# A change to a kernel

A Trainium2 kernel in raw Bass. Each change is traced through the code before it is run; then its result is given, and at the end why.

## The inputs

From the reference program:

~~~python
D_MODEL = 1024
BATCH = 1
SEQ = 256
DEPTH = 1
CHUNK = 64
N_META = 16
META_PAD = CHUNK - N_META
D_MIX = D_MODEL
GLA_HEADS = 4
GLA_VAL = D_MIX // 2
GLA_DV = GLA_VAL // GLA_HEADS
GLA_KEY = GLA_VAL // 2
GLA_DK = GLA_KEY // GLA_HEADS
GLA_GATE_RANK = 16
GLA_TAU = 16.0
SSD_INNER = D_MIX - GLA_VAL
SSD_HEADDIM = 64
SSD_HEADS = SSD_INNER // SSD_HEADDIM
SSD_GROUPS = 2
SSD_HEADS_PER_GROUP = SSD_HEADS // SSD_GROUPS
SSD_STATE = 128
SSD_CONV = 4
SSD_CONV_CH = SSD_INNER + 2 * SSD_GROUPS * SSD_STATE
IN_SPLITS = (GLA_KEY, GLA_KEY, GLA_VAL, GLA_VAL, GLA_GATE_RANK, SSD_INNER, SSD_CONV_CH, SSD_HEADS)
D_IN_PROJ = sum(IN_SPLITS)
N_EXPERTS = 32
TOP_K = 4
D_FF = D_MODEL
SWIGLU_LIMIT = 7.0
SWIGLU_ALPHA = 1.702
MOE_BLOCK = 256
DEEPNORM_ALPHA = (2.0 * DEPTH) ** 0.25
DEEPNORM_BETA = (8.0 * DEPTH) ** -0.25
LN_EPS = 1e-5
RMS_EPS = 1e-6
kernel_name = "hymba_gla_ssd_deepnorm_moe"
~~~

The reference program's inputs, by name, type and shape:

~~~text
x: float32 [1, 256, 1024]
meta_tokens: float32 [16, 1024]
ln_in_g: float32 [1024]
ln_in_b: float32 [1024]
w_in: float32 [1, 1024, 3096]
gla_w_a2: float32 [1, 16, 256]
gla_b_a: float32 [1, 256]
gla_norm_g: float32 [1, 512]
ssd_conv_w: float32 [1, 4, 1024]
ssd_conv_b: float32 [1, 1024]
ssd_dt_bias: float32 [1, 8]
ssd_a_log: float32 [1, 8]
ssd_d: float32 [1, 8]
ssd_norm_g: float32 [1, 512]
w_out: float32 [1, 1024, 1024]
ln1_g: float32 [1, 1024]
ln1_b: float32 [1, 1024]
router_w: float32 [1, 1024, 32]
router_b: float32 [1, 32]
moe_w_gate: float32 [1, 32, 1024, 1024]
moe_w_up: float32 [1, 32, 1024, 1024]
moe_b_gate: float32 [1, 32, 1024]
moe_b_up: float32 [1, 32, 1024]
moe_w_down: float32 [1, 32, 1024, 1024]
moe_b_down: float32 [1, 32, 1024]
ln2_g: float32 [1, 1024]
ln2_b: float32 [1, 1024]
~~~

## The kernel

This version passes the check below. Parts that the changes do not touch are left out, as marked.

~~~python
import concourse.bass as bass
from concourse import mybir
from contextlib import ExitStack
F32 = mybir.dt.float32
BF16 = mybir.dt.bfloat16
I32 = mybir.dt.int32
U32 = mybir.dt.uint32
ALU = mybir.AluOpType
ACT = mybir.ActivationFunctionType
AX_X = mybir.AxisListType.X
P = 128
D = 1024
KT = D // P
SEQ = 256
NT = SEQ // P
META = 16
TOK = META + SEQ
CHUNK = 64
NCH = SEQ // CHUNK
GKEY, GVAL, GH, GDK, GDV, GRANK = 256, 512, 4, 64, 128, 16
TAU = 16.0
SIN, SHD, SHEADS, SGRP, SST, NCONV = 512, 64, 8, 2, 128, 4
XBC = SIN + 2 * SGRP * SST
XC = XBC // P
NE, FF = 32, 1024
LIMIT, SALPHA = 7.0, 1.702
DN_ALPHA = 2.0 ** 0.25
LN_EPS, RMS_EPS = 1e-5, 1e-6
C_Q, C_K, C_V, C_OG, C_A1, C_Z = 0, 256, 512, 1024, 1536, 1552
C_XBC, C_DT = C_Z + SIN, C_Z + SIN + XBC
MH = (slice(0, META), slice(64, 64 + META))
MH1 = 64 + META
SR = 64 + GRANK + SHEADS
HK, HV = GKEY // 2, GVAL // 2
RING = 16
UW = 2048
UPE = 3 * D * FF // (P * UW)
UNROLL = 4
ROUNDS = NE // UNROLL
SPARE = 3
S_AT = (UNROLL - 1) * UPE
SL = 64
NJ = SEQ // SL
MAXX = NT * P * 4 // SL
W_ORDER = [C_XBC + 256 * i for i in range(4)] + [C_K, C_V, C_V + 256, C_Q, C_Z, C_Z + 256, C_OG, C_OG + 256]
U_XBC, U_K, U_V, U_Q, U_Z, U_OG, U_OUT = 0, 4, 5, 7, 8, 10, 12
def build(nc, x, meta, ln_in_g, ln_in_b, w_in, gla_w_a2, gla_b_a, gla_norm_g, ssd_conv_w, ssd_conv_b,
          ssd_dt_bias, ssd_a_log, ssd_d, ssd_norm_g, w_out, ln1_g, ln1_b, router_w, router_b,
          w_gate, w_up, b_gate, b_up, w_down, b_down, ln2_g, ln2_b, out):
    with ExitStack() as ctx:
        def sb(name, shape, dt=F32):
            return ctx.enter_context(nc.sbuf_tensor(name, shape, dt))
        def sem(name):
            return ctx.enter_context(nc.semaphore(name))
        ring = sb("ring", [P, RING, UW])
        arena = sb("arena", [P, 19392])
        bank = [ctx.enter_context(nc.psum_tensor(f"bank{i}", [P, 512], F32)) for i in range(8)]
        def cut(at, *shape, parts=P, dt=F32):
            n = 1
            for s in shape:
                n *= s
            words = n if dt in (F32, I32, U32) else n // 2
            v = arena[0:parts, at:at + words]
            if dt is not F32:
                v = v.bitcast(dt)
            if len(shape) == 2:
                v = v.rearrange("p (a b) -> p a b", a=shape[0])
            if len(shape) == 3:
                v = v.rearrange("p (a b c) -> p a b c", a=shape[0], b=shape[1])
            return v
        xh = cut(0, NT, D)
        metah = cut(2048, D, parts=META)
        k_m = cut(2048, GKEY // 2, parts=MH1)
        v_m = cut(2176, GVAL // 2, parts=MH1)
        la_m = cut(2432, GKEY // 2, parts=MH1)
        hT = cut(3072, KT, TOK)
        mixT = cut(3072, KT, SEQ)
        h1T = cut(3072, KT, SEQ)
        lnbc = cut(5248, 2, D)
        normg = cut(7296, D)
        v_t = cut(8320, NT, GVAL)
        og = cut(8320, NT, GVAL)
        k_t = cut(9344, NT, GKEY)
        tmp = cut(9856, NT, GKEY)
        z_t = cut(9344, NT, SIN)
        o_n = cut(10368, NT, GVAL)
        la = cut(10368, NT, GKEY)
        expD = cut(10880, GKEY // 2, parts=MH1)
        qT = cut(11136, 2, SEQ)
        cacc = cut(11648, 2, TOK)
        csig = cut(12192, 2, TOK)
        CT = cut(12736, SGRP, SEQ)
        xs = cut(13248, 3, SIN)
        y1 = cut(14784, NT, SIN)
        Bt = cut(15808, 3, SGRP * SST)
        Sg = cut(16576, NCH + 1, 2, GDV)
        prow = cut(16576, P, parts=72)
        w_a2e = cut(16704, GKEY, parts=SR)
        w_small = cut(16960, KT, 24)
        Ss = cut(17856, 3, SIN)
        sT = cut(17856, TOK, parts=SR)
        b_dn = cut(11648, D, parts=NE)
        rw = cut(12672, KT, NE)
        rb = cut(12928, NE)
        eid = cut(13100, NE)
        bparts = cut(13248, 2, FF, parts=96, dt=BF16)
        braw = cut(16576, 2, FF, parts=96)
        spare = [cut(at, 2, D) for at in (8320, 16576, 5248)]
        xT = cut(3072, 2, KT, SL)
        a_c = cut(4096, 512)
        s_c = cut(4608, 512)
        u_c = cut(11136, 512)
        hidT = cut(10368, 4, P)
        y_s = cut(14784, 512)
        GT = cut(15296, SEQ, parts=NE)
        selG = cut(7296, 2, NT, P)
        sel = cut(7808, 2, NT, SL)
        selGT = cut(15808, SEQ)
        oh = cut(16064, 2, SL, parts=96, dt=BF16)
        iota = cut(18624, NJ, P)
        tri_s = cut(12960, P)
        z2 = cut(11648, NT, D)
        logit = cut(2048, NT, NE)
        top8 = cut(2112, NT, 8)
        idx8 = cut(2128, NT, 8, dt=U32)
        idxf = cut(2144, NT, 4)
        onehot = cut(2160, NT, 4, NE)
        ghot = cut(2416, NT, 4, NE)
        mask = cut(2672, NT, NE)
        gate = cut(2736, NT, NE)
        posm = cut(2802, NT, NE)
        gate4 = cut(2868, NT, 8)
        flag = cut(8064, 3, NE, parts=1)
        rank = cut(8160, 3 * NE, parts=1)
        xcount = cut(8256, 1, parts=1, dt=I32)
        xlist2 = cut(8260, 2, MAXX, parts=1, dt=I32)
        xlist = xlist2[:, 0, :]
        flag_e = cut(9344, 3, NE, parts=1)
        flag_j = cut(9440, 3, NE, parts=1)
        xlf = cut(9536, 2, MAXX, parts=1)
        xscr = cut(9568, 3 * NE, parts=1)
        small = sb("small", [P, 336])
        o = [0]
        def sm(*shape):
            n = 1
            for s in shape:
                n *= s
            v = small[:, o[0]:o[0] + n]
            o[0] += n
            if len(shape) == 2:
                v = v.rearrange("p (a b) -> p a b", a=shape[0])
            return v
        stats = sm(2, 6)
        mv = sm(3, 2)
# ... lines 155 to 180 left out
        landed = [sem(f"landed{s}") for s in range(RING)]
        spare_in = sem("spare_in")
        unit_used = sem("unit_used")
        half_used = sem("half_used")
# ... lines 185 to 194 left out
        z_ps, z_sig, z_ok, og_ps, og_sig = sem("z_ps"), sem("z_sig"), sem("z_ok"), sem("og_ps"), sem("og_sig")
        y_mid, ssq, rms_in, rms, mix_y, o_ok, mix_o = sem("y_mid"), sem("ssq"), sem("rms_in"), sem("rms"), sem("mix_y"), sem("o_ok"), sem("mix_o")
        mixT_ps, mixT_act, mixT_dve, wout_ps = sem("mixT_ps"), sem("mixT_act"), sem("mixT_dve"), sem("wout_ps")
        var1, rstd1, h1_hat, h1_ok, h1T_ps, h1T_act, h1T_dve, logit_ps = (sem("var1"), sem("rstd1"), sem("h1_hat"), sem("h1_ok"), sem("h1T_ps"),
                                                                          sem("h1T_act"), sem("h1T_dve"), sem("logit_ps"))
        top_ok, gexp, mask_ok, pos_ps, GT_ps, GT_ok = sem("top_ok"), sem("gexp"), sem("mask_ok"), sem("pos_ps"), sem("GT_ps"), sem("GT_ok")
        iota_ok, residual_ok, bparts_ok, list_ok = sem("iota_ok"), sem("residual_ok"), sem("bparts_ok"), sem("list_ok")
        sel_ok, selG_ok, gath_ps, xT_ok, selT_ps, selGT_ok = sem("sel_ok"), sem("selG_ok"), sem("gath_ps"), sem("xT_ok"), sem("selT_ps"), sem("selGT_ok")
        g_ps, u_ps, a_ok, sig_ok, u_ok, as_ok, hid_ok = sem("g_ps"), sem("u_ps"), sem("a_ok"), sem("sig_ok"), sem("u_ok"), sem("as_ok"), sem("hid_ok")
        hidT_ps, hidT_ok, d_ps, yd_ok = sem("hidT_ps"), sem("hidT_ok"), sem("d_ps"), sem("yd_ok")
        scat = [sem(f"scat{t}") for t in range(NT)]
        var2, rstd2, fin = sem("var2"), sem("rstd2"), sem("fin")
        def linker(eng, s):
            n = [0]
            def link(ins):
                n[0] += 1
                ins.then_inc(s, 1)
                eng.wait_ge(s, n[0])
            return link
        def unit_src(e, u):
            m = (w_gate, w_up, w_down)[u // (UPE // 3)]
            q = u % (UPE // 3)
            return m[0, e].rearrange("(k p) n -> p k n", p=P)[:, 2 * q:2 * q + 2, :] if isinstance(e, int) else \
                m[0, bass.ds(e, 1)].rearrange("a (k p) n -> p (a k) n", p=P)[:, 2 * q:2 * q + 2, :]
        def slot(s):
            return ring[:, s, :].rearrange("p (k n) -> p k n", k=2)
        def ring_at(it, i):
            if isinstance(it, int) and it == ROUNDS - 1 and i >= S_AT:
                return None if i < S_AT + SPARE else i - SPARE
            return i
        block = ctx.enter_context(nc.Block())
        @block.sync
        def _(sp):
            for t in range(NT):
                sp.dma_start(xh[:, t, :], x[0, t * P:(t + 1) * P, :]).then_inc(x_in[t], 16)
            sp.dma_start(prow[0:8, :], ln_in_g.rearrange("(c p) -> c p", p=P)).then_inc(params_in, 16)
            sp.dma_start(prow[8:16, :], ln_in_b.rearrange("(c p) -> c p", p=P)).then_inc(params_in, 16)
            sp.dma_start(prow[16:48, :], ssd_conv_w[0].rearrange("j (c p) -> (j c) p", p=P)).then_inc(params_in, 16)
            sp.dma_start(prow[48:56, :], ssd_conv_b[0].rearrange("(c p) -> c p", p=P)).then_inc(params_in, 16)
            sp.dma_start(prow[56:64, :], ln1_g[0].rearrange("(c p) -> c p", p=P)).then_inc(params_in, 16)
            sp.dma_start(prow[64:72, :], ln1_b[0].rearrange("(c p) -> c p", p=P)).then_inc(params_in, 16)
            for n, c0 in enumerate(W_ORDER):
                sp.dma_start(ring[:, n, :].rearrange("p (k n) -> p k n", k=KT),
                             w_in[0, :, c0:c0 + 256].rearrange("(k p) n -> p k n", p=P)).then_inc(landed[n], 16)
                if n == 3:
                    sp.dma_start(w_small[:, :, 0:GRANK], w_in[0, :, C_A1:C_A1 + GRANK].rearrange("(k p) n -> p k n", p=P)).then_inc(small_in, 16)
                    sp.dma_start(w_small[:, :, GRANK:24], w_in[0, :, C_DT:C_DT + SHEADS].rearrange("(k p) n -> p k n", p=P)).then_inc(small_in, 16)
                    sp.wait_ge(zeroed, 1)
                    sp.dma_start(w_a2e[0:GRANK, :], gla_w_a2[0]).then_inc(small_in, 16)
                    sp.dma_start(w_a2e[64:64 + GRANK, :], gla_w_a2[0]).then_inc(small_in, 16)
                    sp.dma_start(w_a2e[24:25, :], gla_b_a).then_inc(small_in, 16)
                    sp.dma_start(dtb, ssd_dt_bias.broadcast_to([P, SHEADS])).then_inc(small_in, 16)
                    sp.dma_start(alog, ssd_a_log.broadcast_to([P, SHEADS])).then_inc(small_in, 16)
                    sp.dma_start(dskip, ssd_d.broadcast_to([P, SHEADS])).then_inc(small_in, 16)
            sp.dma_start(lnbc[:, 0, :], ln_in_g.rearrange("(a n) -> a n", a=1).broadcast_to([P, D])).then_inc(lnin_in, 16)
            sp.dma_start(lnbc[:, 1, :], ln_in_b.rearrange("(a n) -> a n", a=1).broadcast_to([P, D])).then_inc(lnin_in, 16)
            sp.dma_start(normg[:, 0:GVAL], gla_norm_g.broadcast_to([P, GVAL])).then_inc(normg_in, 16)
            sp.dma_start(normg[:, GVAL:D], ssd_norm_g.broadcast_to([P, SIN])).then_inc(normg_in, 16)
            for n in range(4):
                sp.dma_start(ring[:, U_OUT + n, :].rearrange("p (k n) -> p k n", k=KT),
                             w_out[0, :, 256 * n:256 * n + 256].rearrange("(k p) n -> p k n", p=P)).then_inc(landed[U_OUT + n], 16)
            w_used = [(conv_ps, 2), (conv_ps, 4), (conv_ps, 6), (conv_ps, 8), (k_ps, 1), (v_ps, 3), (v_ps, 3), (q_ps, 1),
                      (half_used, 1), (z_ps, 2), (half_used, 2), (og_ps, 2), (wout_ps, 3), (wout_ps, 3), (wout_ps, 4), (wout_ps, 4)]
            def load_spare(q):
                sp.dma_start(spare[q], unit_src(NE - 1, q)).then_inc(spare_in, 16)
            def experts(it):
                first = isinstance(it, int) and it == 0
                for i in range(UPE * UNROLL):
                    at = ring_at(it, i)
                    if at is None:
                        continue
                    before = at - RING
                    if first and i == U_OUT:
                        sp.wait_ge(mixT_ps, 4)
                        load_spare(0)
                        sp.wait_ge(bparts_ok, 1)
                        load_spare(1)
                    if first and before < 0:
                        sp.wait_ge(*w_used[i])
                    else:
                        k, u = before // UPE, before % UPE
                        m, q = u // 4, u % 4
                        if q == 3:
                            sp.wait_ge((g_ps, u_ps, d_ps)[m], it * UNROLL + (k + 1))
                        else:
                            sp.wait_ge(unit_used, (it * UNROLL + k) * 9 + (3 * m + q + 1))
                    sp.dma_start(slot(at % RING), unit_src(it * UNROLL + i // UPE, i % UPE)).then_inc(landed[at % RING], 16)
                    if first and i == RING - 1:
                        sp.wait_ge(h1_ok, NT)
                        load_spare(2)
            experts(0)
            with sp.Fori(1, ROUNDS - 1) as it:
                experts(it)
            experts(ROUNDS - 1)
            sp.wait_ge(g_ps, NE)
            sp.dma_start(lnbc[:, 0, :], ln2_g.broadcast_to([P, D])).then_inc(ln2_in, 16)
            sp.dma_start(lnbc[:, 1, :], ln2_b.broadcast_to([P, D])).then_inc(ln2_in, 16)
            sp.wait_ge(list_ok, 1)
            nx = sp.value_load(xcount[0:1, 0:1], min_val=0, max_val=MAXX)
            with sp.If(nx > 0):
                sp.wait_ge(list_ok, 2)
                with sp.Fori(0, nx) as i:
                    sp.wait_ge(d_ps, i + NE)
                    e = sp.value_load(xlist[0:1, bass.ds(i, 1)], min_val=0, max_val=NE - 1)
                    for u in range(UPE):
                        sp.dma_start(slot(u), unit_src(e, u)).then_inc(landed[u], 16)
            for t in range(NT):
                sp.wait_ge(fin, 2 * t + 1)
                sp.dma_start(out[0, t * P:(t + 1) * P, 0:512], z2[:, t, 0:512]).then_inc(out_done, 16)
        @block.gpsimd
        def _(pool):
            link = linker(pool, pool_step)
            link(nc.gpsimd.memset(ident[:, :], 0.0))
            nc.gpsimd.affine_select(out=ident[:, :], in_=ident[:, :], compare_op=ALU.not_equal, fill=1.0,
                                    base=0, pattern=[[-1, P]], channel_multiplier=1).then_inc(consts, 1)
            nc.gpsimd.memset(ones[:, :], 1.0).then_inc(consts, 1)
            link(nc.gpsimd.memset(tri[:, :], 1.0 / TAU))
            link(nc.gpsimd.affine_select(out=tri[:, :], in_=tri[:, :], compare_op=ALU.is_gt, fill=0.0,
                                         base=0, pattern=[[-1, P]], channel_multiplier=1))
            nc.gpsimd.memset(tri[CHUNK:P, 0:CHUNK], 0.0).then_inc(consts, 1)
            for c in range(XC):
                pool.wait_ge(csig_ok, c + 1)
                if c < 6:
                    dst, at = cacc[:, c % 2, :], slice(0, TOK)
                else:
                    dst, at = CT[:, c - 6, :], slice(META, TOK)
                nc.gpsimd.tensor_tensor(dst, cacc[:, c % 2, at], csig[:, c % 2, at], ALU.mult).then_inc(silu, 1)
# ... lines 322 to 335 left out
            pool.wait_ge(o_ps, 2)
            nc.gpsimd.iota(iota[:, :, :].rearrange("p j (h s) -> p j h s", h=2), [[SL, NJ], [0, 2], [1, SL]], base=0,
                           channel_multiplier=0, allow_small_or_imprecise_dtypes=True).then_inc(iota_ok, 1)
            link(nc.gpsimd.memset(eid, 0.0))
            for q in range(3):
                v = eid[NE * q:NE * (q + 1), 0:NE]
                link(nc.gpsimd.affine_select(out=v, in_=v, compare_op=ALU.not_equal, fill=1.0, base=0, pattern=[[-1, NE]],
                                             channel_multiplier=1))
# ... lines 344 to 356 left out
        def _(act):
            link = linker(act, act_step)
            act.dma_start(metah[:, :], meta).then_inc(meta_in, 16)
            def inv_sqrt(src, dst, wait_for, n, done):
                act.wait_ge(wait_for, n)
                link(nc.scalar.activation(dst, src, ACT.Ln))
                nc.scalar.activation(dst, dst, ACT.Exp, scale=-0.5).then_inc(done, 1)
            def mixT_evac(b, kt):
                nc.scalar.activation(mixT[:, kt:kt + 2, :].rearrange("p a n -> p (a n)"), b[:, :], ACT.Copy).then_inc(mixT_act, 1)
            inv_sqrt(vtmp, rstd, var_in, 1, rstd_in)
            act.wait_ge(pcol_ok, 1)
# ... lines 368 to 371 left out
            def c_evac(c):
                act.wait_ge(cT_ps, c + 1)
                b = bank[7] if c % 2 == 0 else bank[3]
                dst, at = (xs, c * P) if c < 4 else (Bt, (c - 4) * P)
                nc.scalar.activation(dst[:, 0:NT, at:at + P], b[:, 0:2 * P].rearrange("p (t n) -> p t n", t=NT), ACT.Copy)
                nc.scalar.activation(dst[0:META, 2, at:at + P], b[0:META, 2 * P:3 * P], ACT.Copy).then_inc(cT_ok, 1)
            for c in range(XC):
                act.wait_ge(conv, c + 1)
# ... lines 380 to 384 left out
            act.wait_ge(sT_ps, 1)
            nc.scalar.activation(sT[0:24, :], bank[0][0:24, 0:TOK], ACT.Copy)
            nc.scalar.activation(sT[64:SR, :], bank[0][64:SR, 0:TOK], ACT.Copy).then_inc(sT_ok, 1)
            act.wait_ge(dtx_ok, 1)
            act.wait_ge(small_in, 128)
# ... lines 390 to 418 left out
            for t in range(NT):
                act.wait_ge(v_ps, t + 1)
                nc.scalar.activation(v_t[:, t, :], bank[(5, 7)[t]][:, :], ACT.Copy).then_inc(v_ok, 1)
            act.wait_ge(v_ps, 3)
            for m in MH:
                ins = nc.scalar.activation(v_m[m, :], bank[3][m, 0:HV], ACT.Copy)
            ins.then_inc(v_ok, 1)
            act.wait_ge(q_ps, 1)
            nc.scalar.activation(qT[:, :, :].rearrange("p a n -> p (a n)"), bank[5][:, :], ACT.Copy, scale=GDK ** -0.5).then_inc(q_ok, 1)
            for t in range(NT):
                act.wait_ge(z_ps, t + 1)
# ... lines 430 to 462 left out
            def og_sigmoid(t):
                act.wait_ge(og_ps, t + 1)
                nc.scalar.activation(og[:, t, :], bank[(6, 7)[t]][:, :], ACT.Sigmoid).then_inc(og_sig, 1)
            og_sigmoid(0)
            og_sigmoid(1)
            act.wait_ge(mixT_ps, 1)
            mixT_evac(bank[0], 4)
            act.wait_ge(mixT_ps, 2)
            mixT_evac(bank[5], 6)
            act.wait_ge(mixT_ps, 3)
            mixT_evac(bank[6], 0)
            for t in range(NT):
                inv_sqrt(vtmp[:, t:t + 1], rstd[:, t:t + 1], var1, t + 1, rstd1)
                act.wait_ge(h1T_ps, 2 * t + 1)
                for kt in range(4):
                    nc.scalar.activation(h1T[:, kt, t * P:(t + 1) * P], bank[(0, 6)[t]][:, kt * P:(kt + 1) * P], ACT.Identity,
                                         bias=pcol[:, 64 + kt:65 + kt], scale=pcol[:, 56 + kt:57 + kt]).then_inc(h1T_act, 1)
            act.wait_ge(top_ok, 1)
            for t in range(NT):
                ins = nc.scalar.activation(gate4[:, t, 0:4], top8[:, t, 0:4], ACT.Exp, bias=gmax[:, t:t + 1])
            ins.then_inc(gexp, 1)
            act.wait_ge(GT_ps, 1)
            nc.scalar.activation(GT, bank[6][0:NE, 0:SEQ], ACT.Copy).then_inc(GT_ok, 1)
            def xT_evac(n, par, done):
                act.wait_ge(gath_ps, n + 1)
                if done is not None:
                    act.wait_ge(u_ps, done)
                nc.scalar.activation(xT[:, par, :, :].rearrange("p k s -> p (k s)"), bank[7][:, :], ACT.Copy).then_inc(xT_ok, 1)
            def tile(n, par, first, ahead):
                act.wait_ge(a_ok, n + 1)
                nc.scalar.activation(s_c, a_c, ACT.Sigmoid, scale=SALPHA).then_inc(sig_ok, 1)
                if ahead:
                    xT_evac(n + 1, 1 - par, None if first else n)
                act.wait_ge(selT_ps, n + 1)
                nc.scalar.activation(selGT, bank[6][:, 0:SEQ], ACT.Copy).then_inc(selGT_ok, 1)
                act.wait_ge(hidT_ps, n + 1)
                if not first:
                    act.wait_ge(d_ps, n)
                nc.scalar.activation(hidT[:, :, :].rearrange("p c n -> p (c n)"), bank[7][:, :], ACT.Copy).then_inc(hidT_ok, 1)
            xT_evac(0, 0, None)
            for k in range(UNROLL):
                tile(k, k % 2, k == 0, True)
            with act.Fori(1, ROUNDS - 1) as it:
                for k in range(UNROLL):
                    tile(it * UNROLL + k, k % 2, False, True)
            for k in range(UNROLL):
                tile(NE - UNROLL + k, k % 2, False, k < UNROLL - 1)
            act.wait_ge(list_ok, 1)
            nx = act.value_load(xcount[0:1, 0:1], min_val=0, max_val=MAXX)
            with act.If(nx > 0):
                with act.Fori(0, nx) as i:
                    xT_evac(i + NE, 0, i + NE)
                    tile(i + NE, 0, False, False)
            inv_sqrt(vtmp[:, 0:NT], rstd[:, 0:NT], var2, 1, rstd2)
            for t in range(NT):
# ... lines 518 to 521 left out
        def _(pe):
# ... lines 523 to 525 left out
            def keep_clock(b, n):
                for _ in range(n):
                    tr(b[:, 0:P], ident[:, :], ident[:, :])
            def wslot(n, kt, a=0, b=256):
                return ring[:, n, :].rearrange("p (k n) -> p k n", k=KT)[:, kt, a:b]
            pe.wait_ge(consts, 3)
            pe.wait_ge(params_in, 96)
# ... lines 533 to 535 left out
            for kt in range(KT):
                if kt >= 4:
                    pe.wait_ge(hT_act if kt % 2 == 0 else hT_dve, kt // 2 - 1)
                b = bank[kt % 4]
                tr(b[:, 0:META], metah[:, kt * P:(kt + 1) * P], ident[0:META, 0:META])
# ... lines 541 to 546 left out
            def c_transposes(c):
                b = bank[7] if c % 2 == 0 else bank[3]
                pe.wait_ge(silu, c + 1)
                if c == 0:
                    pe.wait_ge(pcol_ok, 1)
                if c >= 2:
                    pe.wait_ge(cT_ok, c - 1)
                src = cacc[:, c % 2, :]
                for t in range(NT):
                    tr(b[:, t * P:(t + 1) * P], src[:, META + t * P:META + (t + 1) * P], ident[:, :])
                tr(b[0:META, 2 * P:3 * P], src[:, 0:META], ident[:, :]).then_inc(cT_ps, 1)
# ... lines 558 to 573 left out
            def token_major(outs, n):
                for t in range(NT):
                    for kt in range(KT):
                        ins = mm(outs[t], hT[:, kt, META + t * P:META + (t + 1) * P], wslot(n, kt), start=kt == 0, stop=kt == KT - 1)
                return ins
            def meta_rows(dst, cols, slots):
                for kt in range(KT):
                    for m, (n, a) in zip(MH, slots):
                        ins = mm(dst[m, :], hT[:, kt, 0:META], wslot(n, kt, a, a + cols), start=kt == 0, stop=kt == KT - 1)
                return ins
            pe.wait_ge(landed[U_K], 16)
            pe.wait_ge(conv, 7)
# ... lines 586 to 633 left out
            def ssd_update(c):
                b = bank[ssd_banks[c]]
                for g in range(SGRP):
                    if c == 0:
                        k, w = Bt[0:META, 2, g * SST:(g + 1) * SST], xs[0:META, 2, g * 256:(g + 1) * 256]
                    else:
                        r = CHUNK * ((c - 1) % 2)
                        k, w = Bt[r:r + CHUNK, (c - 1) // 2, g * SST:(g + 1) * SST], xs[r:r + CHUNK, (c - 1) // 2, g * 256:(g + 1) * 256]
                    ins = mm(b[:, g * 256:(g + 1) * 256], k, w, start=True, stop=True)
                ins.then_inc(us_ps, 1)
# ... lines 644 to 648 left out
            for i in range(2):
                for kt in range(KT):
                    ins = mm(bank[5][:, i * SEQ:(i + 1) * SEQ], wslot(U_Q, kt, i * P, (i + 1) * P), hT[:, kt, META:TOK],
                             start=kt == 0, stop=kt == KT - 1)
            ins.then_inc(q_ps, 1)
            pe.wait_ge(v_ok, 3)
            def gla_update(c):
                b, at = (bank[7], 0) if c == 0 else (bank[3] if c % 2 else bank[2], ((c - 1) // 2) * 256)
                for h in range(GH):
                    if c == 0 and h == 2:
                        link(ins)
                    dst = b[64 * (h % 2):64 * (h % 2) + 64, at + (h // 2) * GDV:at + (h // 2 + 1) * GDV]
                    if c == 0:
                        m, i = MH[h // 2], h % 2
                        kk, vv = k_m[m, i * GDK:(i + 1) * GDK], v_m[m, i * GDV:(i + 1) * GDV]
                    else:
                        r = CHUNK * ((c - 1) % 2)
                        kk, vv = k_t[r:r + CHUNK, (c - 1) // 2, h * GDK:(h + 1) * GDK], v_t[r:r + CHUNK, (c - 1) // 2, h * GDV:(h + 1) * GDV]
                    ins = mm(dst, kk, vv, start=True, stop=True)
                return ins
            gla_update(0).then_inc(ug_ps, 1)
            for c in (1, 3):
# ... lines 671 to 690 left out
            def ssd_out(c):
                pe.wait_ge(Ss_ok, c + 1)
                r = CHUNK * ((c - 1) % 2)
                b = bank[(4, 1)[(c - 1) // 2]]
                for g in range(SGRP):
                    ins = mm(b[r:r + CHUNK, g * 256:(g + 1) * 256], CT[:, g, (c - 1) * CHUNK:c * CHUNK], Ss[:, c % 3, g * 256:(g + 1) * 256],
                             start=True, stop=True)
                ins.then_inc(y_ps, 1)
            pe.wait_ge(silu, XC)
            pe.wait_ge(Ss_ok, 3)
            def gla_out(hb):
                for c in range(1, NCH + 1):
                    r = CHUNK * ((c - 1) % 2)
                    t = (c - 1) // 2
                    for i in range(2):
                        q = qT[64 * hb:64 * hb + 64, i, (c - 1) * CHUNK:c * CHUNK]
                        ins = mm(bank[3 - hb][r:r + CHUNK, t * 256 + i * GDV:t * 256 + (i + 1) * GDV], q,
                                 Sg[64 * hb:64 * hb + 64, c, i, :], start=True, stop=True)
                ins.then_inc(o_ps, 1)
# ... lines 710 to 715 left out
            def mix_transposes(b, src, kts):
                for j, kt in enumerate(kts):
                    for t in range(NT):
                        at = (kt % 4) * P
                        ins = tr(b[:, j * SEQ + t * P:j * SEQ + (t + 1) * P], src[:, t, at:at + P], ident[:, :])
                ins.then_inc(mixT_ps, 1)
            for hf in range(2):
# ... lines 723 to 735 left out
            def out_part(t, kts, first):
                for nb in range(2):
                    b = bank[((1, 4), (2, 3))[t][nb]]
                    for kt in kts:
                        ins = mm(b[:, :], mixT[:, kt, t * P:(t + 1) * P],
                                 ring[:, U_OUT + 2 * nb:U_OUT + 2 * nb + 2, kt * 256:(kt + 1) * 256],
                                 start=first and kt == kts[0], stop=(not first) and kt == kts[-1], skip_group_check=True)
                    if not first:
                        ins.then_inc(wout_ps, 1)
# ... lines 745 to 756 left out
            for t in range(NT):
# ... lines 758 to 771 left out
                if t == 0:
                    keep_clock(bank[1], 18)
            ins.then_inc(logit_ps, 1)
            keep_clock(bank[1], 18)
            pe.wait_ge(mask_ok, 1)
# ... lines 777 to 787 left out
            def start_sums():
                pe.wait_ge(GT_ok, 1)
                for t in range(NT):
                    for h in range(2):
                        mm(bank[2 * t + h][:, :], GT[:, t * P:(t + 1) * P], b_dn[:, h * 512:(h + 1) * 512], start=True, stop=False,
                           skip_group_check=True)
            def add_residual():
                pe.wait_ge(residual_ok, 1)
                for t in range(NT):
                    for h in range(2):
                        mm(bank[2 * t + h][:, :], residual[:, :], xh[:, t, h * 512:(h + 1) * 512], start=False, stop=False,
                           skip_group_check=True)
            def gather(n, par):
                pe.wait_ge(sel_ok, n + 1)
                for kt in range(KT):
                    for t in range(NT):
                        ins = mm(bank[7][:, kt * SL:(kt + 1) * SL], xh[:, t, kt * P:(kt + 1) * P], sel[:, par, t, :], start=t == 0, stop=t == 1)
                ins.then_inc(gath_ps, 1)
            def scatter(n, t):
                pe.wait_ge(yd_ok, n + 1)
                for h in range(2):
                    ins = mm(bank[2 * t + h][:, :], selGT[h * SL:(h + 1) * SL, t * P:(t + 1) * P], y_s[h * SL:(h + 1) * SL, :],
                             start=False, stop=False, skip_group_check=True)
                ins.then_inc(scat[t], 1)
            def tile(n, par, first, unit_at, arrived, gathers, scatters):
                def hidden(m, b, free, done):
                    if not first:
                        pe.wait_ge(free, n)
                    for h in range(2):
                        mm(b[h * SL:(h + 1) * SL, :], oh[:, par, :], bparts[:, m, h * 512:(h + 1) * 512], start=True, stop=False)
                    for q in range(4):
                        arrived(4 * m + q)
                        for k in range(2):
                            kt = 2 * q + k
                            for h in range(2):
                                ins = mm(b[h * SL:(h + 1) * SL, :], xT[:, par, kt, :], unit_at(4 * m + q)[:, k, h * 512:(h + 1) * 512],
                                         start=False, stop=kt == KT - 1)
                        ins.then_inc(done if q == 3 else unit_used, 1)
                pe.wait_ge(selG_ok, n + 1)
                pe.wait_ge(xT_ok, n + 1)
                hidden(0, bank[4], a_ok, g_ps)
                if gathers:
                    gather(n + 1, 1 - par)
                if scatters:
                    scatter(n - 1, 0)
                hidden(1, bank[5], u_ok, u_ps)
                if scatters:
                    scatter(n - 1, 1)
                if first:
                    start_sums()
                for t in range(NT):
                    ins = tr(bank[6][:, t * P:(t + 1) * P], selG[:, par, t, :], ident[:, :])
                ins.then_inc(selT_ps, 1)
                if gathers:
                    pe.wait_ge(xT_ok, n + 2)
                pe.wait_ge(hid_ok, n + 1)
                for c in range(4):
                    ins = tr(bank[7][:, c * P:(c + 1) * P], u_c[:, c * P:(c + 1) * P], ident[:, :])
                ins.then_inc(hidT_ps, 1)
                pe.wait_ge(selGT_ok, n + 1)
                pe.wait_ge(hidT_ok, n + 1)
                for q in range(4):
                    arrived(8 + q)
                    for k in range(2):
                        kt = 2 * q + k
                        for h in range(2):
                            ins = mm(bank[6][h * SL:(h + 1) * SL, :], hidT[:, kt % 4, (kt // 4) * SL:(kt // 4 + 1) * SL],
                                     unit_at(8 + q)[:, k, h * 512:(h + 1) * 512], start=kt == 0, stop=kt == KT - 1)
                    ins.then_inc(d_ps if q == 3 else unit_used, 1)
            def experts(it):
                for k in range(UNROLL):
                    def unit_at(u):
                        at = ring_at(it, UPE * k + u)
                        return spare[u] if at is None else slot(at % RING)
                    def arrived(u):
                        at = ring_at(it, UPE * k + u)
                        if at is None:
                            pe.wait_ge(spare_in, 16 * SPARE)
                        else:
                            pe.wait_ge(landed[at % RING], it * (UPE * UNROLL // RING * 16) + (2 + at // RING) * 16)
                    n = it * UNROLL + k
                    first, last = (isinstance(n, int) and n == m for m in (0, NE - 1))
                    tile(n, k % 2, first, unit_at, arrived, not last, not first)
            pe.wait_ge(h1_ok, NT)
            gather(0, 0)
            pe.wait_ge(bparts_ok, 1)
            experts(0)
            with pe.Fori(1, ROUNDS - 1) as it:
                experts(it)
            add_residual()
            experts(ROUNDS - 1)
            for t in range(NT):
                scatter(NE - 1, t)
            pe.wait_ge(list_ok, 1)
            nx = pe.value_load(xcount[0:1, 0:1], min_val=0, max_val=MAXX)
            with pe.If(nx > 0):
                with pe.Fori(0, nx) as i:
                    gather(i + NE, 0)
                    def arrived(u):
                        uses = 1 + (NE * UPE - SPARE + RING - 1 - u) // RING
                        pe.wait_ge(landed[u], i * 16 + (uses + 1) * 16)
                    tile(i + NE, 0, False, slot, arrived, False, False)
# ... lines 890 to 892 left out
        def _(dve):
# ... lines 894 to 904 left out
            def refine(y, v, t):
                link(tt(t, y, y, ALU.mult))
                link(tt(t, t, v, ALU.mult))
                link(ts(t, t, -0.5, 1.5, ALU.mult, ALU.add))
                link(tt(y, y, t, ALU.mult))
            def moments(src, n, t):
                for i in range(2):
                    last = nc.vector.bn_stats(stats[0:n, i, :], src[:, i * 512:(i + 1) * 512])
                link(last)
                link(nc.vector.bn_aggr(mv[0:n, t, :], stats[0:n, :, :]))
# ... lines 915 to 918 left out
            moments(metah[:, :], META, 2)
            ts(vtmp, mv[:, :, 1], LN_EPS, None, ALU.add).then_inc(var_in, 1)
            dve.wait_ge(pcol_ps, 1)
            copy(pcol, bank[7][:, 0:72]).then_inc(pcol_ok, 1)
# ... lines 923 to 949 left out
            dve.wait_ge(dt_e, 1)
            link(ts(dt_c, dt_a, 1.0, None, ALU.add))
            link(ts(dt_w, dt_c, -1.0, None, ALU.add))
            link(tt(dt_w, dt_a, dt_w, ALU.subtract))
            link(nc.vector.reciprocal(dt_c, dt_c))
# ... lines 955 to 978 left out
            def ssd_scan(c):
                dve.wait_ge(us_ps, c + 1)
                if c == 0:
                    copy(Ss[:, 0, :], bank[1][:, :]).then_inc(Ss_ok, 1)
                    return
                dve.wait_ge(Ss_ok, c)
                if c == NCH:
                    dve.wait_ge(y_ps, 1)
                new = Ss[:, c % 3, :]
                link(tt(new.rearrange("p (h q) -> p h q", h=SHEADS), Ss[:, (c - 1) % 3, :].rearrange("p (h q) -> p h q", h=SHEADS),
                        decs[:, c - 1, :].unsqueeze(2).broadcast_to([P, SHEADS, SHD]), ALU.mult))
                tt(new, new, bank[ssd_banks[c]][:, :], ALU.add).then_inc(Ss_ok, 1)
# ... lines 991 to 994 left out
            for c in range(1, NCH + 1):
                dve.wait_ge(ug_ps, 2 if c % 2 else 3)
                dve.wait_ge(Sg_ok, c)
                b, at = bank[3] if c % 2 else bank[2], ((c - 1) // 2) * 256
                for i in range(2):
                    ins = stt(Sg[:, c, i, :], Sg[:, c - 1, i, :], decg[:, i * 4 + c - 1:i * 4 + c], b[:, at + i * GDV:at + (i + 1) * GDV],
# ... lines 1001 to 1045 left out
            def h1T_evac(t):
                dve.wait_ge(h1T_ps, 2 * t + 2)
                for j in range(4):
                    kt = 4 + j
                    ts(h1T[:, kt, t * P:(t + 1) * P], bank[(5, 7)[t]][:, j * P:(j + 1) * P], pcol[:, 56 + kt:57 + kt],
                       pcol[:, 64 + kt:65 + kt], ALU.mult, ALU.add).then_inc(h1T_dve, 1)
            dve.wait_ge(h_ok, NT)
            for t in range(NT):
# ... lines 1054 to 1059 left out
                link(nc.vector.bn_aggr(mv[:, t, :], stats[:, :, :]))
                ts(vtmp[:, t:t + 1], mv[:, t, 1:2], LN_EPS, None, ALU.add).then_inc(var1, 1)
                if t == 1:
                    h1T_evac(0)
# ... lines 1064 to 1068 left out
            dve.wait_ge(late_in, 48)
            dve.wait_ge(logit_ps, 1)
            link(tt(logit, bank[4][:, 0:NT * NE].rearrange("p (t e) -> p t e", t=NT), rb.unsqueeze(1).broadcast_to([P, NT, NE]), ALU.add))
            for t in range(NT):
                ins = nc.vector.max(top8[:, t, :], logit[:, t, :])
            link(ins)
            ts(gmax, top8[:, :, 0], -1.0, None, ALU.mult).then_inc(top_ok, 1)
            for t in range(NT):
                ins = nc.vector.max_index(idx8[:, t, :], top8[:, t, :], logit[:, t, :])
# ... lines 1078 to 1094 left out
            link(stt(posm[:, :, 0:NE], bank[5][:, 0:NT * NE].rearrange("p (t e) -> p t e", t=NT), 1.0, mask, ALU.add, ALU.mult))
            link(ts(posm[:, :, 0:NE], posm[:, :, 0:NE], -1.0, None, ALU.add))
            dve.wait_ge(mask_ok, 2)
            def select(done, e, par, j=0):
                if done is not None:
                    dve.wait_ge(gath_ps, done)
                    dve.wait_ge(u_ps, done)
                    dve.wait_ge(selT_ps, done)
                at = (slice(e, e + 1) if isinstance(e, int) else bass.ds(e, 1))
                jj = j if isinstance(j, int) else bass.ds(j, 1)
                slots = iota[:, jj, :] if isinstance(j, int) else iota[:, jj, :].rearrange("p a s -> p (a s)")
                for t in range(NT):
                    ins = ts(sel[:, par, t, :], slots[:, 0:SL], posm[:, t, at], None, ALU.is_equal)
                ins.then_inc(sel_ok, 1)
                for t in range(NT):
                    ts(selG[:, par, t, :], slots, posm[:, t, at], gate[:, t, at], ALU.is_equal, ALU.mult)
                ts(oh[:, par, :], ones[0:96, 0:SL], eid[0:96, at], None, ALU.mult).then_inc(selG_ok, 1)
            select(None, 0, 0)
            for j in range(1, NJ):
                ins = ts(flag[:, j - 1, :], bank[5][0:1, 2 * NE:3 * NE], float(SL * j), None, ALU.is_gt)
            link(ins)
            flagf = flag[:, :, :].rearrange("p j e -> p (j e)")
            link(nc.vector.tensor_tensor_scan(rank, flagf, ones[0:1, 0:3 * NE], 0.0, ALU.add, ALU.mult))
            copy(xcount, rank[:, 3 * NE - 1:3 * NE]).then_inc(list_ok, 1)
            def tile(n, par, first, after):
                if after is not None:
                    select(None if first else n, after, 1 - par)
                dve.wait_ge(g_ps, n + 1)
                ts(a_c, bank[4][:, :], LIMIT, None, ALU.min).then_inc(a_ok, 1)
                dve.wait_ge(u_ps, n + 1)
                if not first:
                    dve.wait_ge(hidT_ps, n)
                ts(u_c, bank[5][:, :], LIMIT, -LIMIT, ALU.min, ALU.max).then_inc(u_ok, 1)
                dve.wait_ge(sig_ok, n + 1)
                tt(a_c, a_c, s_c, ALU.mult).then_inc(as_ok, 1)
                dve.wait_ge(u_ok, n + 1)
                dve.wait_ge(as_ok, n + 1)
                stt(u_c, u_c, 1.0, a_c, ALU.add, ALU.mult).then_inc(hid_ok, 1)
                dve.wait_ge(d_ps, n + 1)
                if not first:
                    dve.wait_ge(scat[1], n)
                copy(y_s, bank[6][:, :]).then_inc(yd_ok, 1)
            for k in range(UNROLL):
                tile(k, k % 2, k == 0, k + 1)
            with dve.Fori(1, ROUNDS - 1) as it:
                for k in range(UNROLL):
                    tile(it * UNROLL + k, k % 2, False, it * UNROLL + (k + 1))
            for n in range(NE - UNROLL, NE):
                tile(n, n % 2, False, n + 1 if n < NE - 1 else None)
            nx = dve.value_load(xcount[0:1, 0:1], min_val=0, max_val=MAXX)
            with dve.If(nx > 0):
                dve.wait_ge(scat[1], NE)
                link_x = [0]
                def lx(ins):
                    link_x[0] += 1
                    ins.then_inc(xstep, 1)
                    dve.wait_ge(xstep, link_x[0])
                for j in range(1, NJ):
                    ts(flag_j[:, j - 1, :], flag[:, j - 1, :], float(j), None, ALU.mult)
                lx(tt(flag_e[:, :, :], flag[:, :, :], iota[0:1, 0, 0:NE].unsqueeze(1).broadcast_to([1, 3, NE]), ALU.mult))
                for i in range(MAXX):
# ... lines 1156 to 1166 left out
            for t in range(NT):
# ... lines 1168 to 1171 left out
                link(nc.vector.bn_aggr(mv[:, t, :], stats[:, :, :]))
            ts(vtmp[:, 0:NT], mv[:, 0:NT, 1], LN_EPS, None, ALU.add).then_inc(var2, 1)
            for t in range(NT):
                for h in range(2):
# ... lines 1176 to 1185 left out
_INS = ["x", "meta_tokens", "ln_in_g", "ln_in_b", "w_in", "gla_w_a2", "gla_b_a", "gla_norm_g", "ssd_conv_w", "ssd_conv_b",
        "ssd_dt_bias", "ssd_a_log", "ssd_d", "ssd_norm_g", "w_out", "ln1_g", "ln1_b", "router_w", "router_b",
        "moe_w_gate", "moe_w_up", "moe_b_gate", "moe_b_up", "moe_w_down", "moe_b_down", "ln2_g", "ln2_b"]
def kernel(**inputs):
# ... lines 1190 to 1194 left out
    for name in _INS:
        a = np.ascontiguousarray(inputs[name])
        arrays[f"in_{name}"] = a
        args.append(nc.dram_tensor(f"in_{name}", a.shape, mybir.dt.from_np(a.dtype), kind="ExternalInput").ap())
    args.append(nc.dram_tensor("out_h", (1, SEQ, D), F32, kind="ExternalOutput").ap())
# ... lines 1200 to 1202 left out
~~~

## The check

Each version is built for the chip and then run in the instruction-level simulator with its race detector on. The run must end, and the outputs must be finite and agree with the reference within bounds. A version can fail by a data race, a semaphore race, a deadlock, NaN or inf, wrong values, a read of memory that it has not written, or a refusal by the build. The simulator fills memory that was never written with NaN and refuses most reads of bytes that still belong to an earlier tile. The race detector takes semaphore waits and drains, with what follows from them, as order. Queue order serves between TensorE's matmuls and transposes, except in the row-tile case below; on another engine it does not order a compute instruction's write after an earlier compute instruction's read, whatever the distance. It also counts as data races, when nothing orders them, two engines on one PSUM bank and 32-partition quadrant, reads included; two matmuls from different row tiles of one tiling mode into one bank and quadrant; and two Pool instructions in which different Q7 cores both read or both write the same 16 partitions, the cores being counted from each operand's start partition. A wait on an engine's compute instruction covers its earlier compute instructions. Most reads of SBUF or PSUM bytes last written under another tensor's name are refused, padding included.

## Change 1, to the kernel above

~~~diff
--- before.py
+++ after.py
@@ -37,8 +37,7 @@
 UPE = 3 * D * FF // (P * UW)
 UNROLL = 4
 ROUNDS = NE // UNROLL
-SPARE = 3
-S_AT = (UNROLL - 1) * UPE
+SPARE = 4
 SL = 64
 NJ = SEQ // SL
 MAXX = NT * P * 4 // SL
@@ -102,21 +101,21 @@
         b_dn = cut(11648, D, parts=NE)
         rw = cut(12672, KT, NE)
         rb = cut(12928, NE)
-        eid = cut(13100, NE)
+        eid = cut(13184, NE)
         bparts = cut(13248, 2, FF, parts=96, dt=BF16)
         braw = cut(16576, 2, FF, parts=96)
-        spare = [cut(at, 2, D) for at in (8320, 16576, 5248)]
-        xT = cut(3072, 2, KT, SL)
-        a_c = cut(4096, 512)
-        s_c = cut(4608, 512)
+        spare = [cut(at, 2, D) for at in (8320, 16576, 3072, 5248)]
+        xT = [cut(at, KT, SL) for at in (2048, 12672)]
+        a_c = cut(14272, 512)
+        s_c = cut(15808, 512)
         u_c = cut(11136, 512)
         hidT = cut(10368, 4, P)
         y_s = cut(14784, 512)
         GT = cut(15296, SEQ, parts=NE)
         selG = cut(7296, 2, NT, P)
         sel = cut(7808, 2, NT, SL)
-        selGT = cut(15808, SEQ)
-        oh = cut(16064, 2, SL, parts=96, dt=BF16)
+        selGT = cut(10880, SEQ)
+        oh = cut(15552, 2, SL, parts=96, dt=BF16)
         iota = cut(18624, NJ, P)
         tri_s = cut(12960, P)
         z2 = cut(11648, NT, D)
@@ -219,8 +218,8 @@
         def slot(s):
             return ring[:, s, :].rearrange("p (k n) -> p k n", k=2)
         def ring_at(it, i):
-            if isinstance(it, int) and it == ROUNDS - 1 and i >= S_AT:
-                return None if i < S_AT + SPARE else i - SPARE
+            if isinstance(it, int) and it == ROUNDS - 1:
+                return None if i < SPARE else i - SPARE
             return i
         block = ctx.enter_context(nc.Block())
         @block.sync
@@ -256,7 +255,7 @@
             w_used = [(conv_ps, 2), (conv_ps, 4), (conv_ps, 6), (conv_ps, 8), (k_ps, 1), (v_ps, 3), (v_ps, 3), (q_ps, 1),
                       (half_used, 1), (z_ps, 2), (half_used, 2), (og_ps, 2), (wout_ps, 3), (wout_ps, 3), (wout_ps, 4), (wout_ps, 4)]
             def load_spare(q):
-                sp.dma_start(spare[q], unit_src(NE - 1, q)).then_inc(spare_in, 16)
+                sp.dma_start(spare[q], unit_src(NE - UNROLL, q)).then_inc(spare_in, 16)
             def experts(it):
                 first = isinstance(it, int) and it == 0
                 for i in range(UPE * UNROLL):
@@ -264,6 +263,8 @@
                     if at is None:
                         continue
                     before = at - RING
+                    if before >= 0:
+                        before += i - at
                     if first and i == U_OUT:
                         sp.wait_ge(mixT_ps, 4)
                         load_spare(0)
@@ -280,13 +281,15 @@
                             sp.wait_ge(unit_used, (it * UNROLL + k) * 9 + (3 * m + q + 1))
                     sp.dma_start(slot(at % RING), unit_src(it * UNROLL + i // UPE, i % UPE)).then_inc(landed[at % RING], 16)
                     if first and i == RING - 1:
+                        sp.wait_ge(logit_ps, 1)
+                        load_spare(2)
                         sp.wait_ge(h1_ok, NT)
-                        load_spare(2)
+                        load_spare(3)
             experts(0)
             with sp.Fori(1, ROUNDS - 1) as it:
                 experts(it)
             experts(ROUNDS - 1)
-            sp.wait_ge(g_ps, NE)
+            sp.wait_ge(g_ps, NE - UNROLL + 1)
             sp.dma_start(lnbc[:, 0, :], ln2_g.broadcast_to([P, D])).then_inc(ln2_in, 16)
             sp.dma_start(lnbc[:, 1, :], ln2_b.broadcast_to([P, D])).then_inc(ln2_in, 16)
             sp.wait_ge(list_ok, 1)
@@ -487,7 +490,7 @@
                 act.wait_ge(gath_ps, n + 1)
                 if done is not None:
                     act.wait_ge(u_ps, done)
-                nc.scalar.activation(xT[:, par, :, :].rearrange("p k s -> p (k s)"), bank[7][:, :], ACT.Copy).then_inc(xT_ok, 1)
+                nc.scalar.activation(xT[par][:, :, :].rearrange("p k s -> p (k s)"), bank[7][:, :], ACT.Copy).then_inc(xT_ok, 1)
             def tile(n, par, first, ahead):
                 act.wait_ge(a_ok, n + 1)
                 nc.scalar.activation(s_c, a_c, ACT.Sigmoid, scale=SALPHA).then_inc(sig_ok, 1)
@@ -820,7 +823,7 @@
                         for k in range(2):
                             kt = 2 * q + k
                             for h in range(2):
-                                ins = mm(b[h * SL:(h + 1) * SL, :], xT[:, par, kt, :], unit_at(4 * m + q)[:, k, h * 512:(h + 1) * 512],
+                                ins = mm(b[h * SL:(h + 1) * SL, :], xT[par][:, kt, :], unit_at(4 * m + q)[:, k, h * 512:(h + 1) * 512],
                                          start=False, stop=kt == KT - 1)
                         ins.then_inc(done if q == 3 else unit_used, 1)
                 pe.wait_ge(selG_ok, n + 1)
~~~

### Trace

1. Hunks in order.
 - Constants: `SPARE = 4`; `S_AT` is removed.
 - Layout: `eid`, `spare` (four regions), `xT` (now two regions), `a_c`, `s_c`, `selGT` and `oh` move in `arena`.
 - `ring_at`: round 7 skips units i = 0..3, then uses i - 4.
 - `load_spare`: the source becomes expert 28.
 - `experts` on SP: `before += i - at`; spare 2 waits for `logit_ps`, and spare 3 for `h1_ok`.
 - ln2 loads wait for `g_ps` 29.
 - `xT[par]` is indexed in the ACT evacuation and in the PE matmul.

2. Address map in words during the expert phase: xh 0..2048, xT[0] 2048..2560, mask 2672, gate 2736..2800, posm 2802..2866, spare[2] 3072..5120, spare[3] 5248..7296, selG 7296..7808, sel 7808..8064, flag/rank/xlist 8064..8292, spare[0] 8320..10368, hidT 10368..10880, selGT 10880..11136, u_c 11136..11648, b_dn 11648..12672, xT[1] 12672..13184, eid 13184..13216, bparts 13248..14272, a_c 14272..14784, y_s ..15296, GT ..15552, oh 15552..15616, s_c 15808..16320, spare[1] 16576..18624, iota ..19136. No two overlap, and all end below 19392.

3. `eid` moves to 13184. CT spans 12736..13248, so the new place is CT[1] columns 192..224, read by `ssd_out(4)`. The old place held columns 108..140, chunks 2 and 3. Does `pool.wait_ge(o_ps, 2)` cover `ssd_out(4)`? The PE lines that place it (710 to 715) are left out. Another printed access decides: the iota behind the same wait writes 18624..19136, while `ssd_out(4)` reads `Ss[:, 4 % 3, ...]` = Ss[1], 18368..18880. That version runs clean under a detector that would report this overlap, so the waits ahead of the iota must cover `ssd_out(4)`. The eid memset stands behind the same waits, and its affine_selects are linked.

4. xT[0] lies over logit, top8, idx8, idxf, onehot and the first part of ghot. Its first writer is `xT_evac(0, 0, None)` behind `gath_ps` 1. `gather(0, 0)` waits for `sel_ok` 1, which DVE gives in `select(None, 0, 0)` after posm and after `dve.wait_ge(mask_ok, 2)`. Earlier DVE reads are covered. ACT's own read of top8 precedes `gexp`. The DVE gate lines (1078 to 1094) are partly left out, but gate is formed before selection uses it. Later `select` calls read only iota, posm, gate and eid.

5. xT[1] lies over rw, rb and tri_s. It is first written by `xT_evac(1, 1, None)` behind `gath_ps` 2. PE's router and position matmuls precede that in PE order, and the Trainium skill's TensorE page says matmuls start and complete in program order. DVE reads rb before `sel_ok`. Steady state: `xT_evac(n + 1, 1 - par, n)` waits for `u_ps` n, the end of tile n-1's last read of that half. For n = 30 it waits for tile 29; extras use half 0 with done = i + 32. Ordered. z2 (11648..13696) covers xT[1] and eid only in the tail, after tile 31's scatter.

6. a_c takes xs[2], whose readers belong to the SSD stage. The first write waits for `g_ps` 1, far behind mix, h1 and `bparts_ok`. s_c takes Bt's bytes, and ACT writes it after `a_ok` 1. selGT takes bytes of o_n/expD; o_n was consumed before og's mix transposes, ahead of `selT_ps` 1. oh takes y1[1] columns 256..320, consumed before z_t's mix transposes, and DVE writes it after `logit_ps` 1. Each lies behind a PE instruction later than the old reader. bf16 oh is 2*64/2 = 64 words, as mapped.

7. spare[2] is exactly h1T's 2048 words. h1T's evacuations by ACT and DVE are consumed by the router matmuls, whose last gives `logit_ps`. The new `sp.wait_ge(logit_ps, 1)` precedes the load. Could SP block there for ever? Logits need w_out units, issued earlier on SP, and `late_in`, which SP does not issue. No unit at i >= 16 is needed before logits, so there is no cycle. spare[3] has the former third spare's address and its wait, `h1_ok` NT. spare[0] and spare[1] keep their waits.

8. Spare contents: the four DMAs read `unit_src(28, q)`, q = 0..3. PE in round 7, k = 0, takes `spare[u]` for u = 0..3, the same gate units. Four loads give `spare_in` 64, and PE waits for 16*4 = 64. The DMA page warns that only the full count means that all data landed; that is met.

9. Ring arithmetic. UPE = 12 makes 48 units a round, three uses of each slot. Round 0: i = 0 waits for landed 32, after the projection load's 16. A middle round, it = 3: i = 20, at = 20, needs 144 + 48 = 192; slot 4 has 1 + 9 + 2 = 12 loads, 192. Round 7: i = 4 gives at = 0 and PE waits for 336 + 32 = 368; slot 0 then has 1 + 21 + 1 = 23 loads, 368. i = 47 gives at = 43, slot 11, wait 336 + 64 = 400; loads 1 + 21 + 3 = 25, 400.

10. Does SP free the right occupant in round 7? For at = 0, before = -16 stays: k = -2, u = 8, tile 26 unit 8, the unit in slot 0. At i = 19, at = 15, before = -1 asks `d_ps` 28, tile 27's end. At i = 20, at = 16, before = 0 becomes 4: k = 0, u = 4, `unit_used` 28*9 + 4; slot 0 held unit 4. At i = 47, before = 27 becomes 31, k = 2, u = 7: `u_ps` 31, and slot 11 held i = 31. In other rounds i == at, so the correction adds 0. `unit_used` still rises nine per tile, since spare units increment too.

11. Extras: 380 ring units. For u = 0, (384 - 4 + 15)//16 = 24; for u = 11, 384//16 = 24. Actual counts for slots 0..11 are 24 each, plus the projection use. The first extra wait, 26*16, matches the next load. SP loads after `d_ps` 32, and flag_e, xlf and xscr over spare[0] come after `scat[1]` 32, beyond tile 28.

12. ln2 loads overwrite spare[3]. Its only reader is tile 28 unit 3, whose last matmul (q == 3, m = 0) gives `g_ps` 29. SP waits for exactly that. The two lnbc halves receive no other late write in the printed lines.

13. Legality: `xT[par]` gets Python integers (`k % 2`, `1 - par`, 0), even in hardware loops. Each xT piece has 512 words, matching bank 7's width. Start partitions and PSUM banks are unchanged, so no new bank conflict or quadrant mismatch arises.

14. No fault emerges. The riskiest new access is the DMA into spare[2] over h1T, closed by `sp.wait_ge(logit_ps, 1)`; next is eid over chunk 4 of CT, closed through the iota overlap. What stays open are left-out lines around the gate computation. The forecast is a pass.

Verdict before the run: it passes the check (chance of passing: 90 in 100).

### Result

The version passed the check.

## Why change 1 passed

A near version failed with a data race:

~~~text
RaceCondition: Single-core race (core 0)
WRITE(ring) without proper synchronization with prior op WRITE(ring) that updates landed0 to 368, but this WRITE only waited on landed0 >= 352. Both are SDMA packets (numbered per (queue, engine) ring, over the whole run, in the order their producers registered them): prior is packets on HWDGE queue of SP (qSPDynamicHW) engines 0,1,2,3,4,5,6,7,8,9,10,11,12,13,14,15 (#376 on engine 0); current is packets on HWDGE queue of SP (qSPDynamicHW) engines 0,1,2,3,4,5,6,7,8,9,10,11,12,13,14,15 (#392 on engine 0): same ring (engine 0), but no packet from #376 up to (not including) #392 carries DMB or WB, [cut]
[cut]
~~~

From that version to this one:

~~~diff
--- before.py
+++ after.py
@@ -264,4 +264,6 @@
                         continue
                     before = at - RING
+                    if before >= 0:
+                        before += i - at
                     if first and i == U_OUT:
                         sp.wait_ge(mixT_ps, 4)
~~~

Round 7 is where this could most easily break. `ring_at` now skips units 0 to 3 and returns `i - SPARE`, so ring position `at` holds unit `at + 4`. For `at` = 16, slot 0 holds unit 4, loaded at `at` = 0.

Without `before += i - at`, `before` is 0 and SP waits for `unit_used` 28*9 + 1 = 253, tile 28's unit 0, which comes from `spare[0]`. By then PE has waited on slot 0 only to 6*48 + 64 = 352. The load that brings `landed0` to 368 is not covered, and the next write to the slot can meet it. The message names exactly 368 and 352; the tile and unit are worked out from the code.

With the two lines, `before` is 4 and the wait is 28*9 + 4 = 256. PE gives that increment after `arrived(4)`, whose wait is 336 + 32 = 368, and after its reads of slot 0. The deciding rule, in the message and in the Trainium skill's DMA page, is that two DMAs on one queue that write the same bytes are not ordered; a wait that proves the first complete is needed.

The kernel before the change used the same formula without the shift. Its skip began at i = 36, so `at` reached 44 and `before` only 28, still a unit with `i == at`.

The trace in hindsight. The forecast was right. No step that bears on the result proves false; step 4 leaves `ones`, which `select` also reads for `oh`, out of its list, and the pass shows that this did no harm. Step 10 decided it: it recomputed the occupant for `at` = 16 as unit 4, wait 256, and for i = 47 as unit 31, `u_ps` 31. Step 9 gives the matching 368 on slot 0, the number in the near version's message. Step 14 ranked the `spare[2]` load over `h1T` as riskiest; the near run shows the ring shift to be a tested breaking point. Step 3 placed `ssd_out(4)` ahead of the waits by inference from the iota overlap, because the PE lines are left out; step 4 leaned on the partly left-out gate lines. The pass settles both for the simulator, not for a chip.

To carry over. When loads are skipped so that ring position and unit index part, recompute for each reuse which unit the slot really holds, and check that the free wait names that unit and not the one at the unshifted index.
